# A change to a kernel

A Trainium2 kernel in raw Bass. Each change is traced through the code before it is run; then its result is given, and at the end why.

## The inputs

From the reference program:

~~~python
D_MODEL = 1024
BATCH = 1
SEQ = 512
DEPTH = 2
N_MIXERS = 2
N_A_LAYERS = (DEPTH + 1) // 2
N_B_LAYERS = DEPTH // 2
DIL_CONFIGS = ((128, 1), (512, 4), (2048, 16))
N_GROUPS = len(DIL_CONFIGS)
A_HEADS = 8
A_HEAD_DIM = 128
A_WIDTH = A_HEADS * A_HEAD_DIM
A_QKV_COLS = 3 * N_GROUPS * A_WIDTH
B_HEADS = 8
Q_LORA = 256
KV_LORA = 128
NOPE_DIM = 128
ROPE_DIM = 64
V_DIM = 128
QK_DIM = NOPE_DIM + ROPE_DIM
B_IN_COLS = Q_LORA + KV_LORA + ROPE_DIM
D_FF = 4 * D_MODEL
ROPE_THETA = 10000.0
EPS = 1e-6
Q_BLOCK = 128
NEG_FILL = -1e30
POOL_WINDOWS = (2, 4, 8, 16)
N_POOL_GROUPS = 4
POOL_GROUP_DIM = D_MODEL // 16
POOL_WIDTH = N_POOL_GROUPS * POOL_GROUP_DIM
HEAD_DIM = 64
N_Q_HEADS = D_MODEL // 128
N_KV_HEADS = 2
GROUP = N_Q_HEADS // N_KV_HEADS
Q_WIDTH = N_Q_HEADS * HEAD_DIM
KV_WIDTH = N_KV_HEADS * HEAD_DIM
WINDOW = 128
ROT_DIM = HEAD_DIM // 4
ROPE_THETA_2 = 500000.0
CONV_WIDTH = D_MODEL // 4
CONV_K = 3
N_BRANCHES = 3
FFN_K = 3
ALPHA = (2 * DEPTH) ** 0.25
def setup_inputs(seed=0):
    out = dict(first_inputs(seed))
    for name, value in second_inputs(seed + 1).items():
        if name != "x":
            out[name + "_2"] = value
    return out
def setup_inputs(seed=0):
    import zlib
    import numpy as np
    out = dict(_drawn_inputs(seed))
    spreads = {}
    factors = {'a_q_gain': 6.308,
     'a_k_gain': 5.762,
     'b_q_a_gain': 8.0,
     'b_kv_a_gain': 2.864,
     'b_q_gain': 8.0,
     'b_k_gain': 8.0,
     'pool_scale_2': 2.824,
     'attn_sinks_2': 59.568}
    for name, (base, spread) in spreads.items():
        noise = np.random.default_rng([zlib.crc32(name.encode()), seed]).standard_normal(out[name].shape)
        drawn = base * np.exp(spread * noise) if base else spread * noise
        out[name] = __import__('jax').numpy.asarray(drawn.astype(out[name].dtype))
    for name, factor in factors.items():
        out[name] = (out[name] * factor).astype(out[name].dtype)
    return out
~~~

## The kernel

This version passes the check below. Parts that the changes do not touch are left out, as marked.

~~~python
from contextlib import ExitStack, contextmanager
import numpy as np
import concourse.bass as bass
from concourse import mybir
F32 = mybir.dt.float32
F32R = mybir.dt.float32r
BF16 = mybir.dt.bfloat16
I32 = mybir.dt.int32
ALU = mybir.AluOpType
ACT = mybir.ActivationFunctionType
AX_X = mybir.AxisListType.X
P = 128
S = 512
# ... lines 14 to 30 left out
H_SCALE = 64.0 ** -0.5
# ... lines 32 to 40 left out
P_BQK = 45
N_PAR = 46
# ... lines 43 to 48 left out
M_STEPS, M_PER = 32, 8
def m_round_at(pair):
    return max(M_PER * (pair - 1) - 1, 0)
def m_at(j, lag):
    for pair in range(1, M_STEPS // M_PER):
        if j == m_round_at(pair) + lag:
            return pair
# ... lines 56 to 65 left out
    return first in H_TWIST and first != H_PARTS[-1][0]
class Pos:
    def __init__(self, n, terms=()):
        self.n, self.terms = n, tuple(terms)
# ... lines 70 to 89 left out
        self.at = {name: Pos(0) for name in self.NAMES}
    def take(self, name, k=1):
        at = self.at[name]
        self.at[name] = at + k
# ... lines 94 to 116 left out
def staggered(steps, lags, *pieces):
    for j in range(steps + max(lags)):
        for lag, piece in zip(lags, pieces):
            if 0 <= j - lag < steps:
                piece(j - lag)
def gate_tiles_at(i):
    return 2 if i < 4 else 1 if i <= H_STEPS else 0
def add_waits(eng, sem, pos, k=0):
    if pos.terms or pos.n + k > 0:
        eng.wait_ge(sem, pos.value(k))
def block_program(nc, n_slabs, x_in, weights, consts, tables, masks_a, swaps_a, gains, table_h, layer_in, posn, out):
    with ExitStack() as ctx:
        def sb(name, shape, dt=F32):
            return ctx.enter_context(nc.sbuf_tensor(name, shape, dt))
        def sem(name):
            return ctx.enter_context(nc.semaphore(name))
        XT = sb("XT", [P, KT, S])
        HH = sb("HH", [P, KT, S], F32R)
        HL = sb("HL", [P, KT, S], F32R)
# ... lines 136 to 141 left out
        par = sb("par", [P, N_PAR])
# ... lines 143 to 148 left out
        def tiles_r(at, n):
            return arena_r[:, at * S:(at + n) * S]
        def tiles(at, n=1):
# ... lines 152 to 168 left out
        xg, t1, t2 = tiles(15), tiles(16), tiles(17)
        hf = tiles3(15, NHF)
        rs_first = tiles(36)
        warm = tiles(36)
        relu = tiles3(18, 2)
        prob = tuple(tiles(18 + n) for n in range(6)) + tuple(
            arena[:, 42 * S + 256 + n * S:42 * S + 256 + (n + 1) * S] for n in range(2))
        pT = tiles3(16, 2)
        own = col[:, 0:32]
        st_both, st_other, st_least, st_gap, st_exp, st_weight = (
            xg[:, a:b] for a, b in ((0, 128), (128, 160), (160, 176), (176, 208), (208, 240), (240, 256)))
        qk = tiles3(24, 12)
        vA = tiles(36, 4).rearrange("p (t s) -> p t s", s=512)
        vB = arena[:, 40 * S:42 * S + 256].rearrange("p (t s) -> p t s", s=256)
        lat = tiles3(24, 4)
        msq = tiles3(28, 4)
# ... lines 185 to 190 stand in the diff
        vM2 = tuple(tiles(at, 2).rearrange("p (t s) -> p t s", s=256) for at in (40, 9))
        rs_k = (tiles3(13, 2), tiles3(23, 20)[:, 0:20:19, :])
        smM, pTM = tuple(tiles(18 + n) for n in range(3)), tiles3(21, 2)
        XS = tiles3(26, 8)
        XS4 = XS.rearrange("p (n k) s -> p n k s", k=2)
        SH = tiles_r(34, 6).rearrange("p (m n t) -> p m n t", m=3, n=4)
        SL = tiles_r(5, 6).rearrange("p (m n t) -> p m n t", m=3, n=4)
        x_sum = [tiles(at, 2).rearrange("p (n t) -> p n t", n=4) for at in (40, 5, 7, 9)]
        t_raw = tiles(13, 4).rearrange("p (m j c) -> p m j c", m=4, j=2)
        t_hi, t_lo = (tuple(tiles_r(at + 8 * n, 4).rearrange("p (m j c) -> p m j c", m=4, j=2)
                            for n in range(2)) for at in (18, 22))
        tw_ffn, tw_up = (tiles(at, 3).rearrange("p (n t) -> p n t", t=256) for at in (40, 9))
        tw_out, up_out = tiles3(40, 2), tiles3(9, 2)
        hf2 = tiles3(11, 2)
        cosH, sinH = tiles(0), tiles(1)
        invc = tiles3(2, 2)
# ... lines 207 to 223 left out
        up_sums = [(MH[:, 6:8, :], ML[:, 6:8, :])] + [
            tuple(tiles_r(at, 2).rearrange("p (n t) -> p n t", t=S) for at in pair) for pair in ((34, 36), (38, 40))] + [
            (tiles_r(42, 2).rearrange("p (n t) -> p n t", t=S), rest)]
        XT4 = XT[:, :, :].rearrange("p (n k) s -> p n k s", k=2)
        gx_raw = [tiles(at, 2).rearrange("p (n t) -> p n t", t=256) for at in (24, 26, 28, 30)]
        gx = [(HH[:, 0:KT:2, 256:S], HL[:, 0:KT:2, 256:S])] + [
            tuple(tiles_r(at, 2).rearrange("p (n t) -> p n t", t=256) for at in pair)
            for pair in ((32, 34), (36, 38), (40, 42))]
        g_raw = [tiles(at, 2).rearrange("p (m c) -> p m c", c=256) for at in (20, 22)]
        g_hi, g_lo = ([tiles_r(at, 2).rearrange("p (m c) -> p m c", c=256) for at in pair] for pair in ((28, 24), (30, 26)))
# ... lines 234 to 242 left out
        smH3 = tuple(tiles(36 + n) for n in range(3))
        pTH = tiles3(39, 2)
        rsH, dsq = tiles(37), tiles(38)
        sq8 = tuple(tiles(at) for at in (20, 21, 22, 23, 21, 13, 14, 15))
        t1H, t2H = tiles(40), tiles(41)
        ps = ctx.enter_context(nc.psum_tensor("ps", [P, 8, S], F32))
        psf = ps[:, :, :].rearrange("p b s -> p (b s)")
# ... lines 250 to 255 left out
        w_hi, w_used = sem("w_hi"), sem("w_used")
        w_lo = [sem(f"w_lo{i}") for i in range(SLOTS)]
        w_first = sem("w_first")
        acc_free = [sem("acc_free0"), sem("acc_free1")]
        split_src, split_hi, split_done = sem("split_src"), sem("split_hi"), sem("split_done")
        sq_ready, sq_used = sem("sq_ready"), sem("sq_used")
        sq_low, qk_kept, ones_ready = sem("sq_low"), sem("qk_kept"), sem("ones_ready")
        ts_ready = sem("ts_ready")
        pre_ready = sem("pre_ready")
        rs_ready, qk_done = sem("rs_ready"), sem("qk_done")
        att_s, att_m, att_e, att_n = sem("att_s"), sem("att_m"), sem("att_e"), sem("att_n")
        ap_s, ap_m, ap_e, ap_x, ap_g, ap_w = (sem(f"ap_{n}") for n in "smexgw")
        ap_n, ap_t, ap_c, ap_v, ap_o, ap_h = (sem(f"ap_{n}") for n in "ntcvoh")
        att_t, att_c, att_o, att_h = sem("att_t"), sem("att_c"), sem("att_o"), sem("att_h")
        lat_taken = sem("lat_taken")
        mp_gained, mp_copied, mp_rope = sem("mp_gained"), sem("mp_copied"), sem("mp_rope")
        mp_turned, kr_gained, kr_turned = sem("mp_turned"), sem("kr_gained"), sem("kr_turned")
# ... lines 273 to 278 stand in the diff
        kq_ready, rot_done, qh_done = sem("kq_ready"), sem("rot_done"), sem("qh_done")
        gate_ready = sem("gate_ready")
        gt_hi, gt_low, gt_first, gt_copied = sem("gt_hi"), sem("gt_low"), sem("gt_first"), sem("gt_copied")
        gt_sum, gt_gate = sem("gt_sum"), sem("gt_gate")
        gx_sum, gx_hi, gx_done = sem("gx_sum"), sem("gx_hi"), sem("gx_done")
        vt_ready, vt_turned = sem("vt_ready"), sem("vt_turned")
        h_ready = sem("h_ready")
        ln_half, ln_mean, ln_x, ln_tile = sem("ln_half"), sem("ln_mean"), sem("ln_x"), sem("ln_tile")
        ln_rest, ln_off, ln_ms, ln_dsq = sem("ln_rest"), sem("ln_off"), sem("ln_ms"), sem("ln_dsq")
        ln_var, x_final = sem("ln_var"), sem("x_final")
        ln_last, ln_sum, sq_half = sem("ln_last"), sem("ln_sum"), sem("sq_half")
        off_ready, centred = sem("off_ready"), sem("centred")
        rs_half, src_half, hi_half = sem("rs_half"), sem("src_half"), sem("hi_half")
        dve_held, pe_held = sem("dve_held"), sem("pe_held")
        xs_ready, xs_sum, xs_hi, xs_done = sem("xs_ready"), sem("xs_sum"), sem("xs_hi"), sem("xs_done")
        raw_taken, tw_hi, tw_low, tw_sum = sem("raw_taken"), sem("tw_hi"), sem("tw_low"), sem("tw_sum")
# ... lines 295 to 301 left out
        def bank(g, n):
            return ps[:, 4 * g.mod(2) + n, :]
# ... lines 304 to 308 left out
        def h_scores(g, j, h, w):
            return ps[:, h_bank(g, 4 + j % 2), h * w:(h + 1) * w]
# ... lines 311 to 329 left out
        def m_scores(j):
            return ps[:, (0, 4, 1)[j % 3], :]
        def tw_bank(g, n):
            return ps[:, 4 * g.mod(2) + n, :].rearrange("p (n t) -> p n t", t=256)
# ... lines 334 to 343 left out
        def m_out(j):
            return ps[:, 3 + 4 * (j % 2), 0:P]
# ... lines 346 to 393 left out
        def _(act):
# ... lines 395 to 398 left out
            def high_part(s, w=SLAB):
# ... lines 400 to 403 left out
                act_f(wh[:, n, at:w], raw[:, n, at:w], ACT.Copy)
            def less_high_part(s, w=SLAB):
                n = s.mod(SLOTS)
                at = 256 if twisted(s) else 0
                act_f(wl[:, n, at:w], raw[:, n, at:w], ACT.Identity, scale=-1.0).then_inc(w_hi, 1)
# ... lines 409 to 424 left out
            def write_high(dst, src, s):
                act.wait_ge(split_src, s.value(1))
                act_f(dst, src, ACT.Copy).then_inc(split_hi, 1)
            def first_norm(gain):
# ... lines 429 to 437 left out
                def first_high(slab):
                    act.wait_ge(w_load[slab], 16)
                    act.wait_ge(w_used, slab + 1)
                    act_f(wh[:, slab, :], raw[:, slab, :], ACT.Copy).then_inc(w_hi, 1)
# ... lines 442 to 462 left out
                act_f(ones_r[:, :], ones, ACT.Copy).then_inc(ones_ready, 1)
                act.wait_ge(sq_used, n.value(KT))
                act_f(rs_first, bank(g, 0), ACT.Ln, scale=1.0 / D, bias=cst[:, C_EPS6:C_EPS6 + 1])
                act.drain()
                act_f(rs_first, rs_first, ACT.Exp, scale=-0.5).then_inc(ts_ready, 1)
# ... lines 468 to 488 left out
            def gained_high(gain, t):
                act_f(HH[:, t, :], XT[:, t, :], ACT.Identity, scale=par[:, gain + t:gain + t + 1]).then_inc(split_hi, 1)
# ... lines 491 to 508 left out
            def enter_scale():
                g = c.at["group"]
                act.wait_ge(sq_used, c.at["sq"].value(0))
                act_f(rsn, bank(g, 0), ACT.Ln, scale=1.0 / D, bias=cst[:, C_EPS6:C_EPS6 + 1])
                act.drain()
                act_f(rsn, rsn, ACT.Exp, scale=-0.5).then_inc(ts_ready, 1)
# ... lines 515 to 520 left out
            def a_copies(g, tset, first):
                for t in (first, first + 1):
                    act_f(qk[:, 4 * tset + t, :], bank(g, t), ACT.Copy).then_inc(qk_kept, 1)
# ... lines 524 to 532 left out
            def a_rms(g, n, q, first):
                for t in (first, first + 1):
                    act.wait_ge(sq_used, (n + t).value(1))
                    act.wait_ge(qk_done, (q + t).value(1))
                    act_f(rs[:, t, :], bank(g, t), ACT.Ln, scale=1.0 / P, bias=cst[:, C_EPS6:C_EPS6 + 1])\
                        .then_inc(acc_free[g.mod(2)], 1)
                act.drain()
                for t in (first, first + 1):
                    act_f(rs[:, t, :], rs[:, t, :], ACT.Exp, scale=-0.5).then_inc(rs_ready, 1)
# ... lines 542 to 549 left out
            def a_exps(pair, hd):
                for n, (unit, half, layout, i, first, width) in enumerate(a_steps(hd)):
                    act.wait_ge(ap_m, 16 * pair + 8 * hd + n + 1)
                    p = prob[4 * hd + unit][:, 256 * half + first:256 * half + first + width]
                    act_f(p, p, ACT.Exp, scale=-1.0, bias=a_stat(layout, i, hd, 0),
# ... lines 555 to 558 left out
            def a_turned(pair, g, unit):
                act.wait_ge(ap_t, 8 * pair + unit + 1)
                act_f(pT[:, unit % 2, :], bank(g, unit % 2), ACT.Copy).then_inc(ap_c, 1)
            def a_high(pair, g, hd):
                act.wait_ge(ap_o, 2 * pair + hd + 1)
                act_f(MH[:, 2 * pair + hd, :], a_out(g, hd), ACT.Copy).then_inc(ap_h, 1)
# ... lines 565 to 579 left out
            def a_pair(pair, before, second):
# ... lines 581 to 592 left out
                act_f(vA[:, :, :], ps[:, 4 * g.mod(2):4 * g.mod(2) + 4, :], ACT.Copy).then_inc(acc_free[g.mod(2)], FREE)
# ... lines 594 to 600 left out
                src = ps[:, 4 * g.mod(2) + 2:4 * g.mod(2) + 4, :].rearrange("p b (t s) -> p (b t) s", s=256)
                act_f(vB[64:P, 0:4, :], src[0:64], ACT.Copy)
                act_f(vB[0:64, 1:5, :], src[64:P], ACT.Copy).then_inc(ap_v, 1)
                high_parts(s + (SLOTS + 1), 1)
                return g
            def twist_high(k):
                act.wait_ge(raw_taken, raw_read(TWIST_UNITS[k]))
                act_f(t_hi[k % 2], t_raw, ACT.Copy).then_inc(tw_hi, 1)
            def twist_copy(k, g, tw):
                act.wait_ge(tw_first, k + 1)
                act_f(tw[:, 5], tw_bank(g, 0)[:, 0], ACT.Copy).then_inc(tw_copied, 1)
# ... lines 612 to 618 left out
            def scaled_highs(last_up, layer):
                wait_used(act, last_up)
                act.wait_ge(xs_ready, layer + 1)
                act_f(HH[:, :, 0:256], XS[:, :, 0:256], ACT.Copy)
                act_f(HH[:, 1:KT:2, 256:S], XS[:, 1:KT:2, 256:S], ACT.Copy).then_inc(xs_hi, 1)
            def sum_high(n, layer):
# ... lines 625 to 629 left out
                act_f(dst, x_sum[n], ACT.Copy).then_inc(xs_hi, 1)
# ... lines 631 to 676 left out
            act.dma_start(par[:, :], gains).then_inc(gain_load, 16)
# ... lines 678 to 698 left out
            for t, width in enumerate((256, 128)):
                act.wait_ge(lat_sum, t + 1)
                act_f(rs[:, t, :], bank(g, t), ACT.Ln, scale=1.0 / width, bias=cst[:, C_EPS6:C_EPS6 + 1])\
                    .then_inc(acc_free[g.mod(2)], 2)
                act.drain()
                act_f(rs[:, t, :], rs[:, t, :], ACT.Exp, scale=-0.5).then_inc(lat_rs, 1)
            s = c.take("split", 3)
            for t in range(3):
                write_high(HH[:, t, :], hf[:, t, :], s + t)
            m0, a = c.take("slab", 8), c.take("att", M_STEPS)
            high_parts(m0 + 3, 1, (512,))
            def m_next(k):
                high_parts(m0 + (SLOTS + k), 1, ((768, 512)[k % 2] if SLOTS + k < 8 else SLAB,))
            def m_squares(b, n, first, step=1):
                return act_f(m_sq[:, first:first + step * n:step, :] if n > 1 else m_sq[:, first, :],
                             ps[:, b:b + n, :] if n > 1 else ps[:, b, :], ACT.Square)
            def m_copies(b, n, first, pair):
                return act_f(m_in[pair % 2][:, first:first + n, :], ps[:, b:b + n, :], ACT.Copy)
# ... lines 717 to 722 stand in the diff
                dst = rs_k[pair % 2]
                act.wait_ge(mp_sum, 2 * pair + 2 if pair else 1)
                op = act_f(dst, ps[:, b:b + 2, :], ACT.Ln, scale=1.0 / 192, bias=cst[:, C_EPS6:C_EPS6 + 1])
                if pair:
                    op.then_inc(mp_free, 1)
                act.drain()
                act_f(dst, dst, ACT.Exp, scale=-0.5).then_inc(mp_rs, 1)
            def m_query_scale(b, pair):
                dst = q_scales(pair)
                act.wait_ge(mp_sum, 2 * pair + 1 if pair else 2)
                op = act_f(dst, ps[:, b, 0:P:16], ACT.Ln, scale=1.0 / 192, bias=cst[:, C_EPS6:C_EPS6 + 1])
                if pair:
                    op.then_inc(mp_free, 1)
                act.drain()
                act_f(dst, dst, ACT.Exp, scale=-0.5).then_inc(mp_rs, 1)
            act.wait_ge(mp_rope, 1)
            m_gained(3, 1, 2, 0, P_BQR).then_inc(mp_gained, 1)
            m_squares(3, 1, 2)
            act.wait_ge(mp_proj, 1)
            m_squares(4, 2, 3).then_inc(mp_sq, 1)
            m_copies(4, 2, 3, 0).then_inc(mp_copied, 1)
            wait_used(act, m0)
            m_squares(0, 2, 0).then_inc(mp_sq, 1)
            m_gained(0, 2, 0, 0, P_BQK).then_inc(mp_copied, 1)
            m_key_scale(4, 0)
            wait_used(act, m0 + 1)
            m_values(6, 0).then_inc(mp_v, 1)
            def m_round(j):
# ... lines 751 to 772 stand in the diff
                if pair:
                    m_query_scale(5, pair)
                pair = m_at(j, 5)
                if pair:
                    m_key_scale(5, pair)
                pair = m_at(j, 7)
                if pair:
                    wait_used(act, m0 + (2 * pair + 1))
                    m_values(5, pair).then_inc(mp_v, 1)
                    m_next(2 * pair + 1)
            def m_copy(j):
                act.wait_ge(att_t, (a + j).value(1))
                act_f(pTM[:, j % 2, :], ps[:, 2, :], ACT.Copy).then_inc(att_c, 1)
            def m_exp(j):
                act.wait_ge(att_m, (a + j).value(1))
                act_f(smM[j % 3], smM[j % 3], ACT.Exp, scale=q_scale(j), bias=col[:, 2 + j % 2:3 + j % 2],
                      accum_out=col[:, 4 + j % 2:5 + j % 2]).then_inc(att_e, 1)
            def m_high(j):
                act.wait_ge(att_o, (a + j).value(1))
                act_f(MH[:, j // 4, (j % 4) * P:(j % 4 + 1) * P], m_out(j), ACT.Copy).then_inc(att_h, 1)
            def m_exps(j):
                if j == 0:
                    return
                if j == 1:
                    m_query_scale(2, 0)
# ... lines 798 to 802 left out
            staggered(M_STEPS, (0, 2, 0, 3), m_round, m_copy, m_exps, m_high)
# ... lines 804 to 808 left out
            def copy_high(s, first, g):
                for t in range(4):
                    wait_taken(act, g, t + 1)
                    act_f(HH[:, first + t, :], XT[:, first + t, :], ACT.Copy).then_inc(split_hi, 1)
# ... lines 813 to 819 left out
            def closing(nslab, beta, end=False):
# ... lines 821 to 845 left out
                if end:
                    act_f(t2H, bank(gl, 1), ACT.Copy, scale=-1.0).then_inc(off_ready, 1)
                for k, at in enumerate(HALVES):
# ... lines 849 to 851 left out
                    act_f(rsH[:, at], rsH[:, at], ACT.Exp, scale=-0.5).then_inc(ts_ready if k else rs_half, 1)
                p = c.take("split", KT)
                if not end:
                    act.wait_ge(src_half, ln.value(1))
                    act_f(HH[:, 0, first], XT[:, 0, first], ACT.Identity, bias=lpar[:, beta:beta + 1])\
                        .then_inc(hi_half, 1)
                for t in range(KT):
                    act.wait_ge(split_src, (p + t).value(1))
                    bias = lpar[:, beta + t:beta + t + 1]
                    if t == 0 and not end:
                        act_f(HH[:, 0, second], XT[:, 0, second], ACT.Identity, bias=bias).then_inc(split_hi, 1)
                        less_high_part(s + (nslab - 2))
                        continue
                    if end:
                        act_f(XT[:, t, :], XT[:, t, :], ACT.Identity, bias=bias).then_inc(x_final, 1)
                        continue
                    act_f(HH[:, t, :], XT[:, t, :], ACT.Identity, bias=bias).then_inc(split_hi, 1)
# ... lines 869 to 872 left out
            def up_sum_highs(n):
                for m in range(4):
                    act.wait_ge(up_sum, n + m + 1)
                    act_f(up_sums[m][0], up_raw[m], ACT.Copy).then_inc(up_hi, 1)
            def gate_high(u):
# ... lines 878 to 880 left out
                act_f(g_hi[u % 2], g_raw[u % 2], ACT.Copy).then_inc(gt_hi, 1)
            def gate_sum_high(layer, m):
                act.wait_ge(gx_sum, 4 * layer + m + 1)
                act_f(gx[m][0], gx_raw[m], ACT.Copy).then_inc(gx_hi, 1)
            def set_slab():
                high_parts(c.take("slab") + SLOTS, 1)
            def gate_twisted(k, before):
                g, s, u = c.take("group", 2), c.take("slab", 4), 2 * k
                for i in range(2):
# ... lines 890 to 893 left out
                    act_f(tw_gate[:, 5], tw_bank(g + i, 0)[:, 0], ACT.Copy).then_inc(gt_copied, 1)
# ... lines 895 to 901 left out
            def up_twisted(first, sets, more):
# ... lines 903 to 907 left out
                for i in range(2 * sets):
# ... lines 909 to 911 left out
                    for t in range(2):
                        tap = L_TAPS + 4 * (2 * UP_SETS + first + i // 2) + 2 * t + i % 2
                        act_f(up_y[:, t, :], up_out[:, t, :], ACT.Identity, scale=lpar[:, tap:tap + 1])\
# ... lines 915 to 939 left out
            def up_part(first, sets):
# ... lines 941 to 950 left out
                for k in range(n_twist, sets):
# ... lines 952 to 960 left out
                    for t in range(4):
                        tap = L_TAPS + 4 * (2 * UP_SETS + first + k) + t
                        act_f(ycv[:, yb + t, :], bank(g, t), ACT.Identity, scale=lpar[:, tap:tap + 1])\
# ... lines 964 to 983 left out
            for layer in turns(c, DEPTH2, H_LAYER):
# ... lines 985 to 989 left out
                for dst, t in ((u[:, 0, 16:UP], 0), (u[:, 1, 16:UP], 1), (xc[:, 0, :], 2), (xc[:, 1, :], 3)):
                    act_f(dst, bank(g, t), ACT.Copy).then_inc(acc_free[g.mod(2)], 1)
                g, last = set_of(2)
                wait_used(act, last)
                act_f(qh[:, 4, :], bank(g, 0), ACT.Copy).then_inc(kq_ready, 1)
                act_f(vtH, bank(g, 1), ACT.Copy).then_inc(vt_ready, 1)
                gkv = g
                def values_out():
                    act.wait_ge(vt_turned, hl.value(1))
                    vps = bank(gkv, 2).rearrange("p (t s) -> p t s", s=P)
                    act_f(vzH[:, 0, :, 0:64], vps[:, :, 0:64], ACT.Copy).then_inc(acc_free[gkv.mod(2)], 1)
                    act_f(vzH[:, 1, :, 64:P], vps[:, :, 64:P], ACT.Copy).then_inc(acc_free[gkv.mod(2)], 2)
                g, last = set_of(4, values_out, 2)
                wait_used(act, last)
                for t in range(4):
                    act_f(qh[:, t, :], bank(g, t), ACT.Copy).then_inc(kq_ready, 1)
                def gates_out():
                    g, last = c.at["group"] + (-1), c.at["slab"] + (-1)
                    wait_used(act, last)
                    for dst, t in ((gc[:, 0, :], 2), (gc[:, 1, :], 3), (gb[:, 0, :], 0), (gb[:, 1, :], 1)):
                        act_f(dst, bank(g, t), ACT.Copy).then_inc(acc_free[g.mod(2)], 1)
# ... lines 1011 to 1014 left out
                for t in range(2):
                    act.wait_ge(mix_done, hl.times(2).value(t + 1))
                    act_f(pooled[:, t, :], bank(g, t), ACT.Identity, scale=lpar[:, L_POOL + t:L_POOL + t + 1])\
# ... lines 1018 to 1020 left out
                for t in range(2):
                    act_f(MH[:, t, :], pooled[:, t, :], ACT.Copy).then_inc(split_hi, 1)
                log_and_exp()
                def gate_slab(n, low, half):
                    n, at = (s + (SLOTS + n)).mod(SLOTS), slice(512 * half, 512 * half + 512)
                    if not low:
                        act_f(wh[:, n, at], raw[:, n, at], ACT.Copy)
                    else:
                        op = act_f(wl[:, n, at], raw[:, n, at], ACT.Identity, scale=-1.0)
                        if half:
                            op.then_inc(w_hi, 1)
                def exp_heads(j, a):
# ... lines 1033 to 1036 left out
                    for h in range(2):
                        op = act_f(smH[:, j % 3, h * w:(h + 1) * w], smH[:, j % 3, h * w:(h + 1) * w], ACT.Exp,
                                   scale=H_SCALE, bias=col[:, b + 16 + h:b + 17 + h],
# ... lines 1040 to 1042 left out
                def turned(j):
                    w = 2 * P if j % 4 == 0 else 4 * P
                    act.wait_ge(att_t, (a + j).value(1))
                    act_f(pTH[:, j % 2, 0:w], h_turned(gate, 0, w), ACT.Copy).then_inc(att_c, 1)
                def high(j):
# ... lines 1048 to 1051 left out
                    act_f(MH[:, 2 + j // 4, at], h_out(gate), ACT.Copy)
                    act_f(out_raw[:, at], h_out(gate), ACT.Copy).then_inc(att_h, 1)
                def raw_gates(first):
                    for t in (first, first + 1):
                        act_f(sg[:, t, :], bank(gate, t), ACT.Copy).then_inc(acc_free[gate.mod(2)], 1)
# ... lines 1057 to 1119 left out
        def _(pe):
# ... lines 1121 to 1187 left out
            def tokens(nslab, per_slab, width, of_block, between=None, inside=None):
                n_k = nslab * per_slab
                def body(g, slot, k, kt):
                    for t in range(4):
                        for w, x in ((wh, HH), (wl, HH), (wh, HL)):
# ... lines 1193 to 1197 left out
                            op = mm(dst, of_block(x, kt, t), w[:, slot, k * width:(k + 1) * width],
                                    start=bool(opens and kt == 0 and w is wh and x is HH),
                                    stop=bool(closes and kt == n_k - 1 and x is HL), skip_group_check=width < S)
# ... lines 1201 to 1287 left out
            def a_pair(pair, ready, again, between, before):
# ... lines 1289 to 1291 left out
                g0 = features(4, HH, HL, ready, inside=finish, between=between, at=2)
                g1 = features(4, HH, HL, again, inside=lambda kt: a_sums(g0, 3 * pair, kt))
                g2 = features(4, HH, HL, nothing, inside=lambda kt: a_sums(g1, 3 * pair + 1, kt))
# ... lines 1295 to 1300 left out
            def ffn_sums(m, n):
                if m == 0:
                    return HH[:, 2 * n, 256:S], HL[:, 2 * n, 256:S]
                return SH[:, m - 1, n, :], SL[:, m - 1, n, :]
            def layer_sums(m, n):
                at = slice(256 * (n % 2), 256 * (n % 2) + 256)
                return tuple(x[:, n // 2, at] for x in up_sums[m])
            def gate_sums(m, n):
                return tuple(x[:, n, :] for x in gx[m])
            def twist_set(k, sums, gate=False):
# ... lines 1311 to 1320 left out
                for j in range(2):
                    slot = (s + j).mod(SLOTS)
                    wait_low(s + j)
                    for p in range(2):
# ... lines 1325 to 1333 left out
                        def plain(t, odd):
                            at = slice(256 * t, 256 * t + 256)
                            return HH[:, 2 * n + odd, at], HL[:, 2 * n + odd, at]
# ... lines 1337 to 1350 left out
            def ffn(layer):
                s1 = c.take("split", KT)
                for q in range(4):
                    s = c.take("split", 8)
                    if q == 0:
                        features(4, HH, HL, split_ready(s1), between=norm_sum, at=2)
                        scale_read()
                        features(4, HH, HL, nothing)
# ... lines 1359 to 1395 left out
            g = features(4, HH, HL, split_ready(s1), between=norm_sum, at=2)
# ... lines 1397 to 1408 left out
            m0, a = c.take("slab", 8), c.take("att", M_STEPS)
            def m_weights(k):
                wait_low(m0 + k)
            def m_q(pair, t, b):
                slot = (m0 + 2 * pair).mod(SLOTS)
                for kt in range(2):
# ... lines 1415 to 1417 left out
                    for w, x in ((wh, HH), (wh, HL), (wl, HH)):
                        op = mm(ps[:, b, :], w[:, slot, at:at + P], x[:, kt, :],
                                start=(kt == 0 and w is wh and x is HH), stop=(kt == 1 and w is wl))
                return op
            def m_k(pair, h, b):
                slot = (m0 + (2 * pair + 1)).mod(SLOTS)
                for w, x in ((wh, HH), (wh, HL), (wl, HH)):
                    op = mm(ps[:, b, :], w[:, slot, h * P:(h + 1) * P], x[:, 2, :],
                            start=(w is wh and x is HH), stop=(w is wl))
                return op
            def m_v(pair, b):
                slot = (m0 + (2 * pair + 1)).mod(SLOTS)
                for t in range(4):
                    for w, x in ((wh, HH), (wl, HH), (wh, HL)):
                        op = mm(ps[:, b + t // 2, (t % 2) * 256:(t % 2 + 1) * 256],
                                x[:, 2, t * P:(t + 1) * P], w[:, slot, 256:512],
                                start=(t % 2 == 0 and w is wh and x is HH),
                                stop=(t % 2 == 1 and x is HL), skip_group_check=True)
                return op
            def m_key_sums(n, b):
                pe.wait_ge(mp_added, n)
                for h in range(2):
                    op = mm(ps[:, b + h, :], ones, m_sq[:, 3 + h, :], start=True, stop=True)
                op.then_inc(mp_sum, 1)
            def m_query_sums(n, b):
                pe.wait_ge(mp_added, n)
                for k in range(M_PER):
                    h, r = k // 4, slice(k % 4 * P, (k % 4 + 1) * P)
                    op = mm(ps[:, b, 16 * k:16 * k + 16], m_sq[:, h, r], ones[:, 0:16], start=True, stop=True)
                op.then_inc(mp_sum, 1)
# ... lines 1448 to 1454 left out
                op = m_k(0, h, 4 + h)
            op.then_inc(mp_proj, 1)
            pe.wait_ge(mp_gained, 1)
            mm(ps[:, 2, :], swap_w, m_in[0][:, 2, :], start=True, stop=True).then_inc(mp_turned, 1)
            for t in range(2):
                op = m_q(0, t, t)
            op.then_inc(w_used, 1)
            pe.wait_ge(mp_copied, 1)
            m_key_sums(1, 4)
            m_v(0, 6).then_inc(w_used, 1)
            def m_score(j):
                pair, h, r = j // M_PER, j // 4 % 2, slice((j % 4) * P, (j % 4 + 1) * P)
                if j == 0:
                    pe.wait_ge(mp_copied, 2)
                if j == 1:
                    m_query_sums(2, 2)
# ... lines 1471 to 1478 stand in the diff
            def m_transpose(j):
                if j > 0:
                    pe.wait_ge(att_c, (a + j).value(0))
                pe.wait_ge(att_n, (a + j).value(1))
                for b in range(4):
                    op = nc.tensor.transpose(ps[:, 2, b * P:(b + 1) * P], smM[j % 3][:, b * P:(b + 1) * P], ident)
                op.then_inc(att_t, 1)
            def m_output(j):
                pair, h = j // M_PER, j // 4 % 2
                if j % M_PER == 0:
                    pe.wait_ge(mp_v, pair + 1)
                pe.wait_ge(att_c, (a + j).value(1))
                if j >= 2:
                    pe.wait_ge(mp_low, j - 1)
                for b in range(4):
                    op = mm(m_out(j), vM2[pair % 2][:, b, h * P:(h + 1) * P], pTM[:, j % 2, b * P:(b + 1) * P],
                            start=(b == 0), stop=(b == 3))
                op.then_inc(att_o, 1)
            def m_project(j):
                pair = m_at(j, 0)
                if pair:
                    pe.wait_ge(mp_v, pair)
                    m_weights(2 * pair)
                    m_q(pair, 0, 5)
                    m_q(pair, 2, 6).then_inc(mp_proj, 1)
# ... lines 1504 to 1519 stand in the diff
                    pe.wait_ge(mp_free, 5 * pair - 1)
                    m_key_sums(2 * pair + 2, 5)
                pair = m_at(j, 6)
                if pair:
                    pe.wait_ge(mp_free, 5 * pair)
                    m_v(pair, 5).then_inc(w_used, 1)
            staggered(M_STEPS, (0, 2, 3, 0), m_score, m_transpose, m_output, m_project)
            pe.wait_ge(mp_low, M_STEPS)
            features(4, MH, ML, nothing)
            features(4, MH, ML, nothing)
            ffn(1)
            c.take("split", KT)
            def closing(nslab, xh, xl, end=False):
                g, s, gl = c.take("group"), c.take("slab", nslab), c.take("group")
                ln, n = c.take("ln"), c.take("sq", KT)
                c.take("ts")
                n_k = 2 * nslab
# ... lines 1537 to 1609 left out
            def up_part(first, sets, ready, high_ready=None):
# ... lines 1611 to 1619 left out
                for k in range(n_twist, sets):
                    features(4, HH, HL, ready, high_ready=None if k else high_ready)
# ... lines 1622 to 1629 left out
            for layer in turns(c, DEPTH2, H_LAYER):
                hl = c.take("hl")
                entered = c.at["split"] + (-KT)
                features(4, HH, HL, split_ready(entered),
# ... lines 1634 to 1646 left out
                gkv = features(2, HH, HL, nothing, n_tiles=2, width=256, per_slab=4)
                gq = features(4, HH, HL, nothing, between=after_kv)
                features(4, HH, HL, nothing, between=lambda: rotate(gq, 1, 4))
                gate, s = c.take("group"), c.take("slab", 4)
                a = c.take("att", H_STEPS)
                def gate_tiles(first, n):
                    for i in range(first, first + n):
# ... lines 1654 to 1657 left out
                        for w, x in ((wh, HH), (wh, HL), (wl, HH)):
# ... lines 1659 to 1719 left out
                for half in range(2):
                    for b, (k, at, ready) in enumerate(branches):
# ... lines 1722 to 1727 left out
                        elif half or b:
                            features(4, HH, HL, nothing)
                        features(k, MH, ML, ready, first=at, each_bank=not half and not b)
                s = c.take("split", KT)
                features(4, HH, HL, split_ready(s))
                s1 = closing(4, HH, HL)
# ... lines 1734 to 1738 left out
        def _(dve):
# ... lines 1740 to 1759 left out
            def first_norm(gain):
# ... lines 1761 to 1792 left out
                scaled = lambda first: lambda t, tile: v.scalar_tensor_tensor(
                    out=tile, in0=XT[:, first + t, :], scalar=par[:, gain + first + t:gain + first + t + 1], in1=rs_first,
                    op0=ALU.mult, op1=ALU.mult)
                split(4, scaled(0), hf, parts(HH, HL))
# ... lines 1797 to 1801 left out
                split(2, scaled(4), hf, parts(HH, HL, 4))
                a_lows(lows, 2)
                split(2, scaled(6), hf, parts(HH, HL, 6))
                dve.drain()
            def gained_low(gain, t, s):
                dve.wait_ge(split_hi, (s + t).value(1))
                v.scalar_tensor_tensor(out=HL[:, t, :], in0=XT[:, t, :], scalar=par[:, gain + t:gain + t + 1],
# ... lines 1809 to 1830 left out
            def residual(nslab, half, scale=None):
                g, s = c.take("group"), c.take("slab", nslab)
                residual_of(g, s + (nslab - 1), half, scale)
            def residual_of(g, last, half, scale=None):
                dve.drain()
                wait_used(dve, last)
                for t in range(4):
                    x = XT[:, 4 * half + t, :]
                    if scale is None:
                        op = v.tensor_tensor(x, bank(g, t), x, ALU.add)
                    else:
                        op = v.scalar_tensor_tensor(out=x, in0=x, scalar=scale, in1=bank(g, t), op0=ALU.mult, op1=ALU.add)
# ... lines 1843 to 1858 left out
            def a_tile(hd_tile, n):
# ... lines 1860 to 1863 left out
                v.scalar_tensor_tensor(out=xg, in0=x, scalar=par[:, gain:gain + 1], in1=rs[:, n.mod(4), :],
# ... lines 1865 to 1876 left out
            def a_masked(g, pair, hd):
                for n, (unit, half, layout, i, first, width) in enumerate(a_steps(hd)):
# ... lines 1879 to 1883 left out
                    op = v.tensor_tensor_reduce(
                        out=prob[4 * hd + unit][:, at:at + width], in0=bank(g, unit)[:, at:at + width],
                        in1=mask_a[:, 256 * layout + first:256 * layout + first + width], scale=-A_SCALE, scalar=-NEG,
# ... lines 1887 to 2035 left out
            def scaled_input(layer):
                for t in range(KT):
                    gain = par[:, P_FFN + 8 * layer + t:P_FFN + 8 * layer + t + 1]
# ... lines 2039 to 2041 left out
            def input_sums(layer):
# ... lines 2043 to 2053 left out
                v.tensor_tensor(HL[:, :, 0:256], XS[:, :, 0:256], HH[:, :, 0:256], ALU.subtract)
                v.tensor_tensor(HL[:, 1:KT:2, 256:S], XS[:, 1:KT:2, 256:S], HH[:, 1:KT:2, 256:S], ALU.subtract)\
                    .then_inc(xs_done, 1)
                dve.wait_ge(xs_hi, n + 2)
                v.tensor_tensor(HL[:, 0:KT:2, 256:S], s1, HH[:, 0:KT:2, 256:S], ALU.subtract).then_inc(xs_done, 1)
# ... lines 2059 to 2132 left out
            v.tensor_tensor(par[:, P_BQK:P_BQK + 1], par[:, P_BQN:P_BQN + 1], par[:, P_BKN:P_BKN + 1], ALU.mult)
# ... lines 2134 to 2139 left out
            def normed(t, tile):
                dve.wait_ge(lat_rs, 1 + t // 2)
                return v.scalar_tensor_tensor(out=tile, in0=lat[:, t, :], scalar=par[:, gains3[t]:gains3[t] + 1],
# ... lines 2143 to 2147 left out
            v.tensor_scalar(kg, lat[:, 3, :], par[:, P_BKR:P_BKR + 1], None, ALU.mult).then_inc(kr_gained, 1)
# ... lines 2149 to 2152 left out
            split(3, normed, hf, parts(HH, HL))
# ... lines 2154 to 2158 left out
            def rope_start(pair):
                x = m_in[pair % 2][:, 2, :]
# ... lines 2161 to 2163 left out
            def rope_rest(pair):
                swap32(t2, m_in[pair % 2][:, 2, :], 64)
# ... lines 2166 to 2176 left out
            a = c.take("att", M_STEPS)
# ... lines 2178 to 2184 left out
            v.tensor_tensor(t1, m_in[0][:, 2, :], tab[:, 2, :], ALU.mult)
            dve.wait_ge(mp_sq, 1)
            add_rope_squares(3, msq[:, 3, :])
            dve.wait_ge(mp_turned, 1)
            v.tensor_tensor(t2, ps[:, 2, :], tab[:, 3, :], ALU.mult)
            rope_whole()
            rope_high(0, 0)
            rope_low(0, 0)
            dve.wait_ge(mp_sq, 2)
            add_rope_squares(0, m_sq[:, 2, :])
            def m_prepare(j):
                if j == 0:
                    rope_high(0, 1)
                    rope_low(0, 1)
                pair = m_at(j, 1)
                if pair:
                    rope_start(pair)
                pair = m_at(j, 2)
                if pair:
                    dve.wait_ge(mp_free, 5 * pair - 3)
                    add_rope_squares(0, m_sq[:, 2, :])
                pair = m_at(j, 3)
                if pair:
                    dve.wait_ge(mp_free, 5 * pair - 2)
                    add_rope_squares(3, msq[:, 3, :])
                pair = m_at(j, 4)
                if pair:
                    rope_rest(pair)
                pair = m_at(j, 5)
                if pair:
                    rope_whole()
                    rope_high(pair, 0)
                pair = m_at(j, 6)
                if pair:
                    rope_high(pair, 1)
                    rope_low(pair, 0)
# ... lines 2221 to 2226 stand in the diff
                held(dve, dve_held)
                if j % 4 == 0:
                    dve.wait_ge(mp_rs, 2 * pair + 2 if pair else 1)
                v.tensor_tensor_reduce(out=smM[j % 3], in0=m_scores(j), in1=rs_k[pair % 2][:, h, :], scale=B_SCALE, scalar=NEG,
                                       op0=ALU.mult, op1=ALU.max, accum_out=col[:, j % 2:j % 2 + 1])
                if j == 0:
                    dve.wait_ge(mp_rs, 2)
                dve.drain()
                v.tensor_scalar(col[:, 2 + j % 2:3 + j % 2], col[:, j % 2:j % 2 + 1], q_scale(j), -1.0, ALU.mult, ALU.mult)\
                    .then_inc(att_m, 1)
            m_bottom = normalise_row(S, smM)
            def m_normalise(j):
                dve.wait_ge(att_e, (a + j).value(1))
                m_bottom(j).then_inc(att_n, 1)
            def m_low(j):
# ... lines 2242 to 2248 stand in the diff
            enter_second(P_FFN + 8)
            dve.wait_ge(table_h_load, 32)
            def reduced(dst, shift):
                v.tensor_scalar(t1H, dst, 1.0 / TWO_PI, 0.25 * shift, ALU.mult, ALU.add)
                dve.drain()
                v.tensor_scalar(t1H, t1H, ROUND, ROUND, ALU.add, ALU.subtract)
                dve.drain()
                for part in (6.28125, 0.0019350051879882812, 3.0199157663446332e-07):
                    v.scalar_tensor_tensor(out=dst, in0=t1H, scalar=-part, in1=dst, op0=ALU.mult, op1=ALU.add)
                    dve.drain()
                if shift:
                    v.tensor_scalar(dst, dst, TWO_PI / 4, None, ALU.add)
                    dve.drain()
                op = v.tensor_scalar(dst, dst, 3.1415925, -3.1415925, ALU.min, ALU.max)
                dve.drain()
                return op
# ... lines 2265 to 2272 left out
            def copy_low(s, first):
                for t in range(4):
                    dve.wait_ge(split_hi, (s + t).value(first + 1))
                    v.tensor_tensor(HL[:, first + t, :], XT[:, first + t, :], HH[:, first + t, :], ALU.subtract)\
# ... lines 2277 to 2285 left out
            def closing(nslab, scale, gamma, beta, end=False):
# ... lines 2287 to 2299 left out
                for t in range(4, KT):
                    if scale is None:
                        v.tensor_tensor(x[t], x[t], bank(gl, 0), ALU.subtract)
                    else:
                        v.scalar_tensor_tensor(out=x[t], in0=x[t], scalar=scale, in1=bank(gl, 0),
# ... lines 2305 to 2342 left out
                def low(t):
                    dve.wait_ge(split_hi, (p + t).value(1))
                    v.scalar_tensor_tensor(out=HL[:, t, :], in0=x[t], scalar=lpar[:, beta + t:beta + t + 1],
# ... lines 2346 to 2425 left out
            def down_before_twist(sets, scale):
                k, s = c.at["tw"].n, c.at["slab"] + 2 * sets
                twist_raw(k, s)
                residual(sets, 0, scale)
# ... lines 2430 to 2432 left out
                residual(sets, 1, scale)
# ... lines 2434 to 2477 left out
            for layer in turns(c, DEPTH2, H_LAYER):
# ... lines 2479 to 2549 left out
                def softmax(j, here, before):
# ... lines 2551 to 2554 left out
                    if here:
                        for h in range(2):
                            v.tensor_tensor_reduce(out=smH[:, j % 3, h * w:(h + 1) * w], in0=here(h, w),
                                                   in1=mask_h[:, 256 - w:256], scale=1.0, scalar=NEG, op0=ALU.add,
# ... lines 2559 to 2596 left out
                def merged_low(s, first):
                    for t in range(first, first + 4):
                        dve.wait_ge(split_hi, (s + t).value(1))
                        v.tensor_tensor(HL[:, t, :], mg[:, t, :], HH[:, t, :], ALU.subtract).then_inc(split_done, 1)
# ... lines 2601 to 2655 left out
H_AT = tuple(228 + 120 * layer + 54 for layer in range(2))
# ... lines 2657 to 2677 left out
    for pair in range(A_HEADS // 2):
# ... lines 2679 to 2694 left out
    for pair in range(B_HEADS // 2):
# ... lines 2696 to 2720 left out
        for first, sets in H_PARTS:
# ... lines 2722 to 2806 left out
        for at, name in ((L_LN1G, "ln1_g_2"), (L_LN1B, "ln1_b_2"), (L_LN2G, "ln2_g_2"), (L_LN2B, "ln2_b_2")):
# ... lines 2808 to 2840 left out
~~~

## The check

Each version is built for the chip and then run in the instruction-level simulator with its race detector on. The run must end, and the outputs must be finite and agree with the reference within bounds. A version can fail by a data race, a semaphore race, a deadlock, NaN or inf, wrong values, a read of memory that it has not written, or a refusal by the build. The simulator fills memory that was never written with NaN and refuses most reads of bytes that still belong to an earlier tile.

## Change 1, to the kernel above

~~~diff
--- before.py
+++ after.py
@@ -185,6 +185,9 @@
         kR = tiles(32)
         kg, kt1, kt2 = tiles(18), tiles(19), tiles(20)
         m_in = tuple(tiles3(at, 5) for at in (33, 24))
+        q_hi, k_hi = (tuple(tuple(tiles_r(at + n, 1) for n in range(first, first + 2)) for at in (33, 24)) for first in (0, 3))
+        q_lo = (tuple(tiles_r(38 + n, 1) for n in range(2)), (HH[:, 5, :], HH[:, 6, :]))
+        k_lo = (tuple(tiles_r(n, 1) for n in range(2)), (HH[:, 7, :], HL[:, 7, :]))
         m_sq = tiles3(4, 5)
         kr_hi, kr_lo = HH[:, 3, :], HH[:, 4, :]
         qr2 = (HL[:, 3:5, :], HL[:, 5:7, :])
@@ -273,6 +276,7 @@
         lat_sq, lat_sum, lat_rs = sem("lat_sq"), sem("lat_sum"), sem("lat_rs")
         mp_proj, mp_sq, mp_added, mp_sum = sem("mp_proj"), sem("mp_sq"), sem("mp_added"), sem("mp_sum")
         mp_rs, mp_done, mp_v, mp_free, mp_low = sem("mp_rs"), sem("mp_done"), sem("mp_v"), sem("mp_free"), sem("mp_low")
+        mn_hi, mn_low = sem("mn_hi"), sem("mn_low")
         ang_ready, trig_ready = sem("ang_ready"), sem("trig_ready")
         pool_ready, mix_done, mix_taken = sem("pool_ready"), sem("mix_done"), sem("mix_taken")
         low_done = sem("low_done")
@@ -717,6 +721,10 @@
             def m_gained(b, n, first, pair, gain):
                 return act_f(m_in[pair % 2][:, first:first + n, :], ps[:, b:b + n, :], ACT.Identity,
                              scale=par[:, gain:gain + 1])
+            def m_query_high(b, pair, h):
+                act_f(q_hi[pair % 2][h], ps[:, b, :], ACT.Identity, scale=par[:, P_BQK:P_BQK + 1]).then_inc(mn_hi, 1)
+            def m_key_high(b, pair, h):
+                act_f(k_hi[pair % 2][h], ps[:, b, :], ACT.Copy).then_inc(mn_hi, 1)
             def m_values(b, pair):
                 return act_f(vM2[pair % 2][:, :, :], ps[:, b:b + 2, :].rearrange("p b (t s) -> p (b t) s", s=256), ACT.Copy)
             def m_key_scale(b, pair):
@@ -751,22 +759,22 @@
                 pair = m_at(j, 1)
                 if pair:
                     act.wait_ge(mp_proj, 3 * pair - 1)
+                    m_query_high(5, pair, 0)
                     m_gained(6, 1, 2, pair, P_BQR).then_inc(mp_gained, 1)
-                    m_gained(5, 1, 0, pair, P_BQK)
                     if pair == 1:
                         act.wait_ge(mp_sum, 2)
                     m_squares(5, 2, 0, 2).then_inc(mp_free, 1)
                 pair = m_at(j, 2)
                 if pair:
                     act.wait_ge(mp_proj, 3 * pair)
-                    m_gained(5, 1, 1, pair, P_BQK)
-                    m_copies(6, 1, 3, pair)
+                    m_query_high(5, pair, 1)
+                    m_key_high(6, pair, 0)
                     m_squares(5, 2, 1, 2).then_inc(mp_free, 1)
                 pair = m_at(j, 3)
                 if pair:
                     act.wait_ge(mp_proj, 3 * pair + 1)
-                    m_squares(5, 1, 4)
-                    m_copies(5, 1, 4, pair).then_inc(mp_free, 1)
+                    m_key_high(5, pair, 1)
+                    m_squares(5, 1, 4).then_inc(mp_free, 1)
                     if pair > 1:
                         m_next(2 * pair)
                 pair = m_at(j, 4)
@@ -1471,8 +1479,13 @@
                     pe.wait_ge(mp_rs, 1)
                 if j % 4 == 0:
                     pe.wait_ge(mp_done, 2 * pair + h + 1)
-                x = m_in[pair % 2]
-                mm(m_scores(j), x[:, h, r], x[:, 3 + h, :], start=True, stop=False)
+                if pair:
+                    q, k = ((x[0][pair % 2][h], x[1][pair % 2][h]) for x in ((q_hi, q_lo), (k_hi, k_lo)))
+                    mm(m_scores(j), q[0][:, r], k[0], start=True, stop=False)
+                    mm(m_scores(j), q[0][:, r], k[1], start=False, stop=False)
+                    mm(m_scores(j), q[1][:, r], k[0], start=False, stop=False)
+                else:
+                    mm(m_scores(j), m_in[0][:, h, r], m_in[0][:, 3 + h, :], start=True, stop=False)
                 rope = qr2[pair % 2][:, h, r]
                 mm(m_scores(j), rope, kr_hi, start=False, stop=False)
                 mm(m_scores(j), rope, kr_lo, start=False, stop=True).then_inc(att_s, 1)
@@ -1504,16 +1517,19 @@
                 pair = m_at(j, 1)
                 if pair:
                     pe.wait_ge(mp_free, 5 * pair - 4)
+                    pe.wait_ge(mn_low, 4 * pair - 3)
                     m_q(pair, 1, 5).then_inc(w_used, 1)
                     m_weights(2 * pair + 1)
                     m_k(pair, 0, 6).then_inc(mp_proj, 1)
                 pair = m_at(j, 2)
                 if pair:
                     pe.wait_ge(mp_free, 5 * pair - 3)
+                    pe.wait_ge(mn_low, 4 * pair - 1)
                     m_k(pair, 1, 5).then_inc(mp_proj, 1)
                 pair = m_at(j, 3)
                 if pair:
                     pe.wait_ge(mp_free, 5 * pair - 2)
+                    pe.wait_ge(mn_low, 4 * pair)
                     m_query_sums(2 * pair + 1, 5)
                 pair = m_at(j, 4)
                 if pair:
@@ -2221,6 +2237,24 @@
                 pair = m_at(j, 7)
                 if pair:
                     rope_low(pair, 1)
+            def m_nope_lows(j):
+                pair = m_at(j, 1)
+                if pair:
+                    m_query_low(5, pair, 0)
+                pair = m_at(j, 2)
+                if pair:
+                    m_query_low(5, pair, 1)
+                    m_key_low(6, pair, 0)
+                pair = m_at(j, 3)
+                if pair:
+                    m_key_low(5, pair, 1)
+            def m_query_low(b, pair, h):
+                dve.wait_ge(mn_hi, 4 * pair - 3 + h)
+                v.scalar_tensor_tensor(out=q_lo[pair % 2][h], in0=ps[:, b, :], scalar=par[:, P_BQK:P_BQK + 1],
+                                       in1=q_hi[pair % 2][h], op0=ALU.mult, op1=ALU.subtract).then_inc(mn_low, 1)
+            def m_key_low(b, pair, h):
+                dve.wait_ge(mn_hi, 4 * pair - 1 + h)
+                v.tensor_tensor(k_lo[pair % 2][h], ps[:, b, :], k_hi[pair % 2][h], ALU.subtract).then_inc(mn_low, 1)
             def m_top(j):
                 pair, h = j // M_PER, j // 4 % 2
                 dve.wait_ge(att_s, (a + j).value(1))
@@ -2242,7 +2276,7 @@
                 dve.wait_ge(att_h, (a + j).value(1))
                 at = slice((j % 4) * P, (j % 4 + 1) * P)
                 v.tensor_tensor(ML[:, j // 4, at], m_out(j), MH[:, j // 4, at], ALU.subtract).then_inc(mp_low, 1)
-            staggered(M_STEPS, (0, 1, 4, 0), m_top, m_normalise, m_low, m_prepare)
+            staggered(M_STEPS, (0, 0, 1, 4, 0), m_nope_lows, m_top, m_normalise, m_low, m_prepare)
             residual(4, 0)
             enter_first(P_FFN + 8)
             residual(4, 1)
~~~

### Trace

**Step 1. The diff, hunk by hunk.**
- Views: `q_hi`, `k_hi` are F32R views of tiles 33, 34 and 36, 37 (even pairs) or 24, 25 and 27, 28 (odd pairs). `q_lo` is tiles 38, 39 or `HH[:,5]`, `HH[:,6]`. `k_lo` is tiles 0, 1 or `HH[:,7]`, `HL[:,7]`.
- Semaphores: `mn_hi`, `mn_low` are new.
- ACT helpers: `m_query_high` and `m_key_high` read PSUM bank `b` and increment `mn_hi`.
- ACT `m_round`: lags 1, 2 and 3 use these helpers on banks 5 and 6. At lag 3 the square moves after the copy.
- PE `m_score`: for pair > 0, three F32R products replace one F32 product.
- PE `m_project`: waits on `mn_low` at 4p-3, 4p-1 and 4p.
- DVE: `m_nope_lows` is added, with low parts read from banks 5 and 6.
- DVE `staggered`: the new piece comes first, with lag 0.

**Step 2. Do the semaphore counts agree?** ACT increments `mn_hi` four times per pair, in the order q0, q1, k0, k1. Pair 1 therefore gives 1, 2, 3, 4, and pair 3 gives 9, 10, 11, 12. DVE waits for `4 * pair - 3 + h` (1, 2 for pair 1) and `4 * pair - 1 + h` (3, 4). For pair 3 these are 9, 10, 11, 12. DVE increments `mn_low` in the same order. PE waits for 1, 3, 4 in pair 1 and 9, 11, 12 in pair 3. Each semaphore has one incrementing engine, so no value can be met by another source.

**Step 3. Are banks 5 and 6 overwritten too early?** Lag 1: `m_q(pair, 1, 5)` waits for `mp_free` 5p-4 (ACT squares) and `mn_low` 4p-3 (DVE read of bank 5). Bank 6 held only the rope query, which DVE does not read. Lag 2: `m_k(pair, 1, 5)` waits for 4p-1, covering q1 on bank 5 and k0 on bank 6. Lag 3: `m_query_sums(..., 5)` waits for 4p, covering k1. Every PE write follows both readers.

**Step 4. Can ACT and DVE be in one bank at once?** At lag 1, `m_query_high(5, pair, 0)` increments `mn_hi`. ACT then runs `m_squares(5, 2, 0, 2)`, reading banks 5 and 6, while DVE may already run `m_query_low` on bank 5. Lag 2 has the same overlap on banks 5 and 6, and lag 3 has it on bank 5, where the square now follows the increment. No line orders these read pairs. The Trainium skill's PSUM page states that two engines in one bank and quadrant collide on the chip even when both read, with `PSUM_COLLISION` and wrong data. This is a genuine hazard on silicon. For the simulator, neither read changes a byte, so their order cannot change a value. Whether its detector counts two reads as a bank conflict is not shown. The place remains open.

**Step 5. Is there a deadlock at pair 1?** `m_round_at(1)` is max(-1, 0) = 0. PE runs `m_score(0)`, then `m_project(0)`, which brings `mp_proj` to 2. DVE trip 0 waits in `m_top(0)` for `mp_rs` 2, from ACT's `m_query_scale(2, 0)` in `m_exps(1)`. That follows ACT `m_round(1)`, which needs `mp_proj` 2 and `mp_sum` 2. `mp_sum` 2 comes from `m_query_sums(2, 2)` in PE `m_score(1)`, ahead of the new `mn_low` wait in `m_project(1)`. DVE then reaches trip 1, finds `mn_hi` 1 and releases PE. No cycle arises.

**Step 6. Middle and last pairs.** For pair 2 the round is 7. PE `m_project(8)` waits for `mn_low` 5 from DVE trip 8, first piece. That needs ACT `m_round(8)`, which needs `mp_proj` 5 from `m_project(7)`. ACT trip 7 needs `att_m` only up to 8, given before DVE trip 8. PE trip 8 needs `att_n` 7, for the transpose of row 6, from DVE trip 7. At trip 9, ACT needs `mp_proj` 6 from `m_project(8)`, already released. At trip 10, `mp_proj` 7 comes from `m_project(9)`, which needs `mn_low` 7 from DVE trip 9. Pair 3, round 15, repeats this at trips 16 to 18. All fall within 32 steps.

**Step 7. Do the scores see finished operands?** PE passes `mn_low` 4p at lag 3, before the pair's first score: round 7 gives trip 10 against score 16, round 0 gives trip 3 against score 8. DVE incremented only after `mn_hi`, so both parts are complete. Pair 0 still reads `m_in[0]`, written by the unchanged start with `m_gained(0, 2, 0, 0, P_BQK)` and `m_copies(4, 2, 3, 0)`.

**Step 8. Is a buffer reused while PE still reads it?** Pair 2 writes tiles 33, 34, 36, 37 after `m_project(7)`, which follows `m_score(7)`, pair 0's last. Pair 3 writes tiles 24, 25, 27, 28 and the HH/HL rows after `m_project(15)`, behind `m_score(15)`. Matmuls finish in program order on the tensor engine, by the Trainium skill, so `mp_proj` proves the older reads done. DVE inherits that through `mn_hi`.

**Step 9. Do the new addresses meet live data?** `HH[:, 3:5]` is `kr_hi`/`kr_lo`, the latents are rows 0 to 2 and `qr2` is `HL[:, 3:7]`, so `HH[:, 5:8]` and `HL[:, 7]` are clear of all three. Tiles 38 and 39 lie between `m_in[0]` (33–37) and `vM2[0]` (40, 41); `rs_k[1]` is 23 and 42. Tile 28 starts `msq`, but only `msq[:, 3]`, tile 31, is used in this loop. Tiles 0 and 1 are clear of `m_sq` (4–8); they become `cosH`, `sinH` later. The load of `table_h` and the place of `tab` are left out, so the last point is unconfirmed.

**Step 10. Legality and values.** `m_query_low` has one PSUM tensor, one SBUF tensor and a pointer scalar. `m_key_low` likewise has one PSUM input. ACT writes F32R in SBUF, as `HH` is written. Products hi·hi + hi·lo + lo·hi match the kernel's other split products. Only the first has `start=True`, and the rope product keeps `stop=True`. `m_squares` still reads ungained PSUM, and the gain still multiplies only q. The dropped F32 writes had no printed reader besides the score.

**Step 11. Weighing.** Counts, waits and operands close. The riskiest new access is DVE's read of bank 5: PE's overwrite is closed by `pe.wait_ge(mn_low, 4 * pair - 1)` and its neighbours, while the overlap with ACT's read stays unordered. If the detector counts read against read, a bank conflict would come first, already in pair 1. As no value depends on that order, a pass is the likelier forecast, with B as the main risk.

Verdict before the run: it passes the check (chance of passing: 64 in 100).

### Result

The version failed with a data race.

~~~text
PsumBankConflict: PSUM bank conflict (core 0): DVE READ(ps) and the earlier Activation READ(ps) both use PSUM bank 5, partitions 0-31, and nothing orders them: the earlier instruction is Activation instruction #834 and engine DVE is only synchronized with Activation instructions through #832.
Prior Instruction I-2658 : ACT Activation out=[dt.float32@arena_set+2560:[[22784, 128], [1024, 2], [1, 512]]] in=[dt.float32@ps_set+2560:[[4096, 128], [1, 1024]], 0, 1, 0] func=ActivationFunctionType.Square  update:S[mp_free]++1
Current Instruction I-23602 : DVE TensorScalarPtr wait:S[mn_hi]>=2 out=[dt.float32r@HH_set+3072:[[4096, 128], [1, 512]]] in=[dt.float32@ps_set+2560:[[4096, 128], [1, 512]], dt.float32@par_set+45:[[46, 128], [1, 1]], dt.float32r@arena_r_49_set+12800:[[22784, 128], [1, 512]]] op0=AluOpType.mult reverse0=False op1=AluOpType.subtract reverse1=False apply_transpose=False is_tensor_scalar_addr=False is_scalar_tensor_tensor=True is_tensor_tensor_scan=False negate_second_output=False  update:S[mn_low]++1
~~~

## Trying a fix

Step 4 found it: at lag 2 of pair 1, DVE's `m_query_low(5, 1, 1)`, after `mn_hi` 2, reads bank 5 beside ACT's unordered `m_squares(5, 2, 1, 2)`, instruction #834; #832 is `m_query_high`. Lags 1 and 3 need the same: `mp_free`, which the square increments.

~~~diff
--- before.py
+++ after.py
@@ -2241,11 +2241,14 @@
                 pair = m_at(j, 1)
                 if pair:
+                    dve.wait_ge(mp_free, 5 * pair - 4)
                     m_query_low(5, pair, 0)
                 pair = m_at(j, 2)
                 if pair:
+                    dve.wait_ge(mp_free, 5 * pair - 3)
                     m_query_low(5, pair, 1)
                     m_key_low(6, pair, 0)
                 pair = m_at(j, 3)
                 if pair:
+                    dve.wait_ge(mp_free, 5 * pair - 2)
                     m_key_low(5, pair, 1)
             def m_query_low(b, pair, h):
~~~

In pair 1 `mp_free` reaches 1, 2 and 3 with the squares of lags 1, 2 and 3, each ACT's last read of banks 5 and 6 there; ACT returns only after `mp_proj`, which PE gives after `mn_low`. The squares need nothing from a later DVE step: `mp_sum` 2 comes from `m_score(1)`, ahead of the new PE waits. So no cycle is added. Left-out uses of tiles 0 and 1 remain the main risk. Chance of passing: 85 in 100.

The patched version passed the check.

The run confirms that ordering DVE's low-part reads behind ACT's squares cures the fault; the patched version was not run on a chip. It gives up their overlap, and at lag 2 also that of `m_query_low` with `m_key_high`. The wait at lag 1 is redundant for pair 1, and no run tested a wait alone. "ACT returns only after `mp_proj`" fails after lag 3: there `m_query_scale` waits for `mp_sum`, itself behind `mn_low`.

## Why change 1 failed

The message reports two unordered reads in one bank and quadrant. The Trainium skill's PSUM page gives the rule: ScalarE and VectorE reads of one bank and quadrant at the same time collide, raising `PSUM_COLLISION` and mostly returning wrong data. A chip is exposed whenever the reads overlap (not run). Before the change, by the printed lines, ACT was the only reader of banks 5 and 6 at these lags, and PE waited for `mp_free` before it wrote there again.

The trace in hindsight. Step 4 found the pair and cited the PSUM rule, then argued that "neither read changes a byte, so their order cannot change a value" and left open whether the detector counts two reads. Step 11 turned that into a pass. The check itself lists data races, and the cited rule includes reads against reads; an unordered pair was enough, whatever the bytes.

Step 4's "No line orders these read pairs" is also too broad. At lag 1 of pair 1, DVE reaches trip 1 only after `m_top(0)` passes `dve.wait_ge(mp_rs, 2)`. That increment comes from `m_query_scale(2, 0)` in `m_exps(1)`, which ACT issues after `m_round(1)` and its square. Step 5 listed this chain but did not apply it to step 4. The chain leaves lag 2 of pair 1 as the first exposed place, where the message falls. Lag 1 of later pairs and lag 3 were also exposed by the printed lines (the failing run stopped before them); the patched version orders both.

To carry over. When a second engine starts reading a PSUM bank after one instruction's semaphore, list the first engine's later accesses to that bank in the same 32-partition quadrants, reads included, and make sure that each is ordered against the new read.
